# A change to a kernel

A Trainium2 kernel in raw Bass. Each change is traced through the code before it is run; then its result is given, and at the end why.

## The inputs

From the reference program:

~~~python
D_MODEL = 2048
BATCH = 1
SEQ = 256
DEPTH = 2
PLE_DIM = 256
EPS = 1e-6
QBLK = 128
NEG_INF = -1e30
BIG = 1e6
NSA_HEADS = 8
NSA_KV = 2
NSA_GROUP = NSA_HEADS // NSA_KV
NSA_HD = 128
CMP_STRIDE = 16
CMP_LEN = 2 * CMP_STRIDE
SEL_LEN = 64
SEL_TOPK = 16
WIN = 512
N_BRANCH = 3
DIFF_HEADS = 8
DIFF_QK = 64
DIFF_V = 2 * DIFF_QK
A_Q = NSA_HEADS * NSA_HD
A_KV = NSA_KV * NSA_HD
A_GATE = NSA_HEADS * N_BRANCH
B_QK = DIFF_HEADS * 2 * DIFF_QK
B_V = DIFF_HEADS * DIFF_V
ATTN_IN = A_Q + 6 * A_KV + A_GATE + 2 * B_QK + B_V
MIX_OUT = A_Q + B_V
LRU_W = D_MODEL
LRU_BLOCKS = 8
LRU_BW = LRU_W // LRU_BLOCKS
CONV_W = 4
LRU_C = 8.0
D_FF = -(-8 * D_MODEL // (3 * 256)) * 256
N_ATTN = (DEPTH + 1) // 2
N_REC = DEPTH // 2
kernel_name = "hybrid_nsa_diff_rglru_trunk"
~~~

The reference program's inputs, by name, type and shape:

~~~text
x: float32 [1, 256, 2048]
p: float32 [2, 1, 256, 256]
g_mix: float32 [2, 2048]
g_ffn: float32 [2, 2048]
g_ple: float32 [2, 2048]
g_final: float32 [2048]
w_in_attn: float32 [1, 2048, 5656]
cmp_pe_k: float32 [1, 32, 128]
cmp_w1_k: float32 [1, 32, 128, 128]
cmp_w2_k: float32 [1, 128, 128]
cmp_pe_v: float32 [1, 32, 128]
cmp_w1_v: float32 [1, 32, 128, 128]
cmp_w2_v: float32 [1, 128, 128]
diff_lq1: float32 [1, 64]
diff_lk1: float32 [1, 64]
diff_lq2: float32 [1, 64]
diff_lk2: float32 [1, 64]
diff_subln: float32 [1, 8, 128]
w_out_attn: float32 [1, 2048, 2048]
w_in_rec: float32 [1, 2048, 4096]
conv_w: float32 [1, 4, 2048]
conv_b: float32 [1, 2048]
lru_wa: float32 [1, 8, 256, 256]
lru_ba: float32 [1, 2048]
lru_wx: float32 [1, 8, 256, 256]
lru_bx: float32 [1, 2048]
lru_lambda: float32 [1, 2048]
w_out_rec: float32 [1, 2048, 2048]
w_ffn_gate: float32 [2, 2048, 5632]
w_ffn_up: float32 [2, 2048, 5632]
w_ffn_down: float32 [2, 5632, 2048]
w_ple_proj: float32 [2, 256, 2048]
w_ple_gate: float32 [2, 2048, 2048]
~~~

## The kernel

This version passes the check below. Parts that the changes do not touch are left out, as marked.

~~~python
from contextlib import ExitStack
import math
import numpy as np
import concourse.bass as bass
from concourse import mybir
F32 = mybir.dt.float32
F32R = mybir.dt.float32r
BF16 = mybir.dt.bfloat16
ALU = mybir.AluOpType
ACT = mybir.ActivationFunctionType
AX_X = mybir.AxisListType.X
P = 128
NT = 2
S = NT * P
D = 2048
KD = D // P
DFF = 5632
KF = DFF // P
CW = 512
# ... lines 20 to 22 left out
HEADS = 8
KVG = 4
HD = 128
NCMP = 15
CSTR = 16
DQK = 64
Q_A, KV_A, G_A = 0, 1024, 2560
Q_B, K_B, V_B = 2584, 3608, 4632
NGATE = 24
NEG = -1e30
BIGF = 3e38
LAM_INIT = 0.8 - 0.6 * math.exp(-0.3 * 0)
LRU_C = 8.0
NBLK = 8
XPAD = 260
W1_AT = [("gkvc", 1), ("kvsw", 0)]
START_BANKS = (4, 2)
FINAL = ((("v", 0, 1024), ("v", 1024, 2048)),
         (("v", 0, 512), ("a", 1280, 1664), ("v", 512, 1280), ("a", 1664, 2048)))
WARM_UP = (6, 6)
X_PARTS = (0, 256, 512, 1024, 1536, 2048)
START_ORDER = [("x", 0), ("w", 0), ("x", 1), ("w", 1)]
START_ORDER += [(kind, n) for n in range(2, 8) for kind in "wx"]
# ... lines 46 to 51 stand in the diff
        self.moved = moved
class Phase:
    def __init__(self, name, pairs, slots, kinds, src, cols, weight, first_turn=None, loop=False,
                 gain=None, dst=None, norm=None, stat=None):
        self.name, self.pairs, self.slots, self.kinds = name, pairs, slots, kinds
        self.src, self.cols, self.weight, self.loop = src, cols, weight, loop
        self.first_turn = first_turn
        self.gain, self.dst = gain, dst
        self.norm = norm
        self.stat = stat
def build_phases():
    resid = Kind("resid", "v", 2, True, moved=3)
    ph = []
    def attn(name, kinds, cols, first=False, slots=(8, 8)):
        ph.append(Phase(name, 1, slots, kinds, "B", cols, ("w_in_attn", "w_in_attn"),
                        first_turn=first, norm=0))
    qk = Kind("qk", "a", 2)
    vb = Kind("vb", "v")
    attn("qa", (qk, qk), (Q_A, Q_A + CW), first=True)
    attn("gkvc", (Kind("gates", "v", 2), Kind("kvc", "v", 2)), (G_A, KV_A), slots=(4, 8))
    attn("kvsw", (Kind("kvs", "v", 1), Kind("kvw", "v", 1)), (KV_A + CW, KV_A + 2 * CW))
    attn("qk0", (qk, qk), (Q_B, K_B))
    attn("qk1", (qk, qk), (Q_B + CW, K_B + CW))
    attn("vb", (vb, vb), (V_B, V_B + CW))
    for layer in range(2):
        if layer:
            ph.append(Phase("xb", 2, (8, 8), (Kind("xb", "v", 2),) * 2, "B", (0, CW),
                            ("w_in_rec",) * 2, first_turn=True, norm=3))
            ph.append(Phase("yb", 2, (8, 8), (Kind("yb", "a", 2),) * 2, "B", (D, D + CW),
# ... lines 81 to 84 left out
        ph.append(Phase(f"ffn{layer}", 11, (8, 8), (Kind("gate", "a"), Kind("up", "v", moved=11)), "A",
                        (0, 0), (f"w_gate{layer}", f"w_up{layer}"), first_turn=True, loop=True,
# ... lines 87 to 97 left out
    for p in ph:
        if p.name == "out0":
            turn, hi = turn + 8, hi + 8
        p.slot0, p.v0, p.turn0, p.hi0 = slot, dict(va), turn, hi
        p.per_slot = sum(p.slots)
        p.move0 = move
        p.turns, p.his = turn_no(p, p.pairs, 0) - turn, hi_no(p, p.pairs, 0) - hi
        p.per_v = {e: sum(k.evac == e for k in p.kinds) for e in "va"}
        slot += p.per_slot * p.pairs
        turn += p.turns
        hi += p.his
        move += sum(k.moved for k in p.kinds) if p.loop else p.kinds[0].moved
        for e in "va":
            va[e] += p.per_v[e] * p.pairs
    for a, b in zip([None] + ph[:-1], ph):
        b.before = a
    return ph
def slot_no(p, i, r, j):
    return i * p.per_slot + (p.slot0 + r * p.slots[0] + j)
def chunk_end(p, i, r):
    return slot_no(p, i, r, p.slots[r])
def evac_no(p, i, r):
    e = p.kinds[r].evac
    before = sum(k.evac == e for k in p.kinds[:r])
    return e, i * p.per_v[e] + (p.v0[e] + before + 1)
# ... lines 123 to 130 stand in the diff
    return p.turn0 + sum(banks_of(p, *c) for c in chunks_before(p, i, r))
def hi_no(p, i, r):
    return p.hi0 + sum(banks_of(p, *c) for c in chunks_before(p, i, r) if p.kinds[c[1]].split)
def moves_before(p, i, r):
    return i + p.move0 if p.loop else p.move0 + min(2 * i + r, p.kinds[r].moved)
def move_no(p, i, r):
    return moves_before(p, i, r) + 1
def two_before(p, i, r):
    if isinstance(i, int) and i == 0:
        return (p.before, p.before.pairs - 1, r) if p.before else None
    return (p, i - 1, r)
def slot_shape(p, r, j):
    if is_proj(p, j):
        return 0, 2, 0, CW
    if p.slots[r] == 4:
        return 4 * j, 4, 0, NGATE
    return 2 * j, 2, 0, CW
def is_last(p, i, r):
    return p.name == "ple1" and isinstance(i, int) and (i, r) == (1, 1)
def turn_slot(q, i, r):
    return 1 if q.name == "out1" and isinstance(i, int) and (i, r) == (0, 0) else 3
# ... lines 152 to 172 left out
def unit_at(t, lag):
    return AT_UNIT.index(t - lag) if t - lag in AT_UNIT else None
def trunk(nc, x, p, g_mix, g_ffn, g_ple, g_final, w_in_attn, cmp_pe_k, cmp_w1_k, cmp_w2_k,
# ... lines 176 to 181 left out
    with ctx:
# ... lines 183 to 198 left out
        stage = put("stage", [NT, CW])
# ... lines 200 to 232 left out
        qaT = at("qaT", [HEADS, S], F32, a_off)
# ... lines 234 to 259 left out
        xbT = at("xbT", [KD, XPAD], F32, s_off)
        xc = at("xc", [KD, S], F32, s_off + KD * XPAD * 4)
        yT = at("yT", [KD, S], F32, s_off + KD * XPAD * 4 + KD * S * 4)
        i_t = at("i_t", [2, 2, S], F32, s_off + KD * XPAD * 4 + 2 * KD * S * 4)
        gf = at("gf", [D], F32, s_off)
        fin = at("fin", [NT, D], F32, s_off + 8192)
        ps = ctx.enter_context(nc.psum_tensor("ps", [P, 8, CW], F32))
        TP, EX = 4, 6
        def sem(name):
            return ctx.enter_context(nc.semaphore(name))
        x_in = [sem(f"x_in{c}") for c in range(len(X_PARTS) - 1)]
        vec_in = sem("vec_in")
        p_in = sem("p_in")
        raw_in = [sem(f"raw_in{s}") for s in range(NRING)]
        hi_ready, lo_ready, w_used = sem("hi_ready"), sem("lo_ready"), sem("w_used")
        evac = {"v": sem("evac_v"), "a": sem("evac_a")}
        turned, turn_hi, turn_used = sem("turned"), sem("turn_hi"), sem("turn_used")
        tiles_turned, tiles_hi, tiles_ready = sem("tiles_turned"), sem("tiles_hi"), sem("tiles_ready")
        consts, ident_ready, gmix_in = sem("consts"), sem("ident_ready"), sem("gmix_in")
        pool_step = sem("pool_step")
        vrow_clear = sem("vrow_clear")
        sg_ready = sem("sg_ready")
        vec_turned, vec_ready = sem("vec_turned"), sem("vec_ready")
        p_turned, p_hi, p_ready = sem("p_turned"), sem("p_hi"), sem("p_ready")
        gcol_ready = sem("gcol_ready")
# ... lines 285 to 290 stand in the diff
        kz_clear = sem("kz_clear")
        scored, softmin, expd, prob_ready = sem("scored"), sem("softmin"), sem("expd"), sem("prob_ready")
        pT_made, pT_ready, pv_done, o_done = sem("pT_made"), sem("pT_ready"), sem("pv_done"), sem("o_done")
        sel_ready, z_clear, z_part, z_copied = (sem("sel_ready"), sem("z_clear"), sem("z_part"), sem("z_copied"))
        cz_ready, z_done, gelu_done, w2_done, kv_cmp = (sem("cz_ready"), sem("z_done"), sem("gelu_done"),
                                                        sem("w2_done"), sem("kv_cmp"))
        c_scored, c_shift, c_exp, c_prob = sem("c_scored"), sem("c_shift"), sem("c_exp"), sem("c_prob")
        c_T, c_Tr, c_pv, c_out = sem("c_T"), sem("c_Tr"), sem("c_pv"), sem("c_out")
        lam_dots, lam_exps = sem("lam_dots"), sem("lam_exps")
        sp_arg, sp_exp = sem("sp_arg"), sem("sp_exp")
        b_sq, b_ms, b_rms, o_ready = sem("b_sq"), sem("b_ms"), sem("b_rms"), sem("o_ready")
        conv_step = sem("conv_step")
        lru_in = [sem(f"lru_in{b}") for b in range(NBLK)]
        r_mm, r_sig, i_used = sem("r_mm"), sem("r_sig"), sem("i_used")
        r_exp, r_m, r_sqrt, r_h, r_hi, r_lo = (sem("r_exp"), sem("r_m"), sem("r_sqrt"), sem("r_h"),
                                               sem("r_hi"), sem("r_lo"))
        coef_ready, r_scan = sem("coef_ready"), sem("r_scan")
        ple_half, fin_part = sem("ple_half"), sem("fin_part")
        last_gate, last_half = sem("last_gate"), sem("last_half")
        gf_in, fin_ready, stored = sem("gf_in"), {"v": sem("fin_ready_v"), "a": sem("fin_ready_a")}, sem("stored")
        W = {"w_in_attn": w_in_attn[0], "w_out_attn": w_out_attn[0], "w_in_rec": w_in_rec[0],
             "w_out_rec": w_out_rec[0]}
# ... lines 313 to 318 left out
        W = {k: v.rearrange("(k p) n -> p k n", p=P) for k, v in W.items()}
# ... lines 320 to 322 left out
        def walk(run_chunk, after):
            prev = None
            for q in phases:
                run_chunk(q, 0, 0, prev)
                run_chunk(q, 0, 1, (q, 0, 0))
                prev = (q, q.pairs - 1, 1)
                if q.loop:
# ... lines 330 to 334 left out
            after(prev)
# ... lines 336 to 341 left out
        def tiles_of(t, c):
            return t[:, slice(4 * c, 4 * c + 4) if isinstance(c, int) else bass.ds(4 * c, 4), :]
        def column(q, i, r):
            return i if q.loop else 2 * i + r
        def finished_at(q, i, r, j, prev):
            c = None
            if j == 0 and prev and prev[0].slots[prev[2]] <= 9:
                c = two_before(q, i, r)
            elif j == 8 and q.slots[r] > 9:
                c = prev
            return c if c is not None and is_moved(*c) else None
# ... lines 353 to 359 left out
        def _(sp):
            def load_slot(q, i, r, j):
# ... lines 362 to 366 left out
                col = q.cols[r] + c0 + i * (CW if q.loop else 2 * CW)
                weight = q.weight[r].replace("gate", "proj") if is_proj(q, j) else q.weight[r]
                src = W[weight][:, k0:k0 + nk, bass.ds(col, w)]
                dst = raw[:, s, 0:nk * w].rearrange("p (k n) -> p k n", k=nk)
                sp.dma_start(dst, src).then_inc(raw_in[s], 16)
# ... lines 372 to 385 left out
            def load_x(n):
                cols = slice(X_PARTS[n], X_PARTS[n + 1])
# ... lines 388 to 394 left out
            def load_positions(kind, j):
                if kind and j == 0:
                    sp.wait_ge(vec_turned, 2)
                l = slice(4 * j, 4 * j + 4)
                sp.dma_start(w1[kind][:, l], (cmp_w1_k, cmp_w1_v)[kind][0][l].rearrange("l d e -> d l e")
                             ).then_inc(w1_in[kind], 16)
            def run_chunk(q, i, r, prev):
                for j in range(q.slots[r]):
                    if q.name == "qa" and r == 0 and j in X_AT:
                        load_x(X_AT[j])
                    load_slot(q, i, r, j)
                    if q.name == "qa" and r == 0 and j in VEC_AT:
                        load_vectors(*VEC_AT[j])
                    if q.name == "xb" and i == 0 and r == 1:
                        load_gates(q, j)
                    if (q.name, r) in W1_AT:
                        load_positions(W1_AT.index((q.name, r)), j)
                if q.name == "qa" and r == 1:
# ... lines 413 to 424 left out
            def after(prev):
# ... lines 426 to 473 left out
        def _(act):
# ... lines 475 to 483 left out
            def evacuate(q, i, r):
                kind = q.kinds[r].name
                if q.kinds[r].evac != "a" and kind != "ple":
                    return
                if not is_last(q, i, r):
                    act.wait_ge(w_used, chunk_end(q, i, r) - (kind == "ple"))
                act.wait_ge(rstd_ready, q.norm + 1)
                for m in range(NT):
                    acc = ps[:, 2 * r + m, :]
                    rs = rstd[:, q.norm, m:m + 1]
                    if kind == "gate":
                        if m == 0 and not (isinstance(i, int) and i == 0):
                            act.wait_ge(tiles_ready, move_no(q, i - 1, 1))
                        elif m == 0:
                            act.wait_ge(tiles_ready, q.move0)
                        ins = nc.scalar.activation(sg[:, m], acc, ACT.Silu, scale=rs)
                    elif kind == "ple":
                        if m == 0 and 2 * i + r > 0:
                            act.wait_ge(evac["v"], evac_no(q, i, r)[1] - 1)
                        if m == 0:
                            act.wait_ge(tiles_ready, moves_before(q, i, r))
                        ins = nc.scalar.activation(sg[:, m], acc, ACT.Sigmoid, scale=rs)
# ... lines 506 to 511 stand in the diff
            def turn_split(dst, k0, t0, gain, bank=4, banks=(0, 1)):
                for b in banks:
                    act.wait_ge(turned, t0 + (b + 1))
                    for f in range(2):
                        o = dst[0][:, k0 + 2 * b + f, :] if isinstance(k0, int) else \
                            dst[0][:, bass.ds(k0 + (2 * b + f), 1), :]
                        src = ps[:, bank + b, f * S:(f + 1) * S]
                        if gain is None:
                            ins = nc.scalar.activation(o, src, ACT.Copy)
                        else:
                            ins = nc.scalar.activation(o, src, ACT.Copy, scale=gain(k0 + 2 * b + f))
                    ins.then_inc(turn_hi, 1)
            def round_tiles(q, i, r):
                c = column(q, i, r)
                hi = X[q.dst][0]
                act.wait_ge(tiles_turned, move_no(q, i, r))
                if q.gain is None:
                    ins = nc.scalar.activation(tiles_of(hi, c), sgT, ACT.Copy)
                else:
                    for k in range(4):
                        ins = nc.scalar.activation(hi[:, 4 * c + k], sgT[:, k], ACT.Copy,
# ... lines 533 to 546 left out
            def aftermath(q, i, r):
                k = q.kinds[r]
                col = column(q, i, r)
                if k.split and banks_of(q, i, r):
                    g = (lambda kt: gain_ap(q.gain, kt)) if q.gain is not None else None
                    turn_split(X[q.dst], 4 * col, turn_no(q, i, r), g)
                if q.stat is not None:
                    done = evac["v"], evac_no(q, i, r)[1]
                    first = (ple_half, 4 * (q.name == "ple1") + col + 1) if k.name == "ple" else done
                    squares(q.stat, col, (first, done))
                    if col == 3:
                        root(q.stat)
            def run_chunk(q, i, r, prev):
                if not prev:
                    return
                in_attention = q.norm == 0 or q.name == "out0"
                for j in range(q.slots[r]):
                    if j == 7 and in_attention:
                        aftermath(*prev)
# ... lines 566 to 568 left out
                    if (c := finished_at(q, i, r, j, prev)) is not None:
                        round_tiles(*c)
                    if j == 1 and prev[0].slots[prev[2]] == 4:
                        aftermath(*two_before(q, i, r))
                    if j == turn_slot(q, i, r) + 4 and not in_attention:
                        aftermath(*prev)
                    if q.norm == 3 or q.name == "out1":
                        griffin(slot_no(q, i, r, j) - NRING - named["xb"].slot0)
                    if q.name == "qa" and j < 2:
# ... lines 578 to 582 left out
                    if q.name == "qa" and j == 2:
                        root(0)
                    if j == 3:
                        evacuate(*prev)
# ... lines 587 to 592 left out
            def after(prev):
                q, i, r = prev
                for m in range(NT):
# ... lines 596 to 599 left out
                    else:
                        act.wait_ge(last_gate, 1)
                        act.wait_ge(evac["v"], evac_no(q, i, r)[1] - 1)
                    nc.scalar.activation(sg[:, m], acc, ACT.Sigmoid, scale=rs).then_inc(sg_ready, 1)
                    nc.scalar.activation(tiny[:, 13 + m:14 + m], ident[:, 0:1], ACT.Sqrt)
                    if m:
                        act.wait_ge(evac["v"], evac_no(q, i, r)[1])
# ... lines 607 to 626 left out
            def attention(t):
# ... lines 628 to 633 left out
                if t == AT_GATES:
                    act.wait_ge(turn_used, turn_no(named["gkvc"], 0, 1))
                    nc.scalar.activation(gates_sb[:], gates_sb[:], ACT.Sigmoid).then_inc(gates_ready, 1)
                if t in AT_ZCOPY:
                    kind = AT_ZCOPY.index(t)
                    act.wait_ge(z_part, kind + 1)
                    act.wait_ge(z_clear, 1)
                    for q in range(NQ):
                        rows = slice(32 * q, 32 * q + 2 * NCMP)
                        ins = nc.scalar.activation(z_q[rows, kind], ps[rows, EX + kind, 0:HD], ACT.Copy)
                    ins.then_inc(z_copied, 1)
                if t - 1 in AT_ZSUM:
                    kind = AT_ZSUM.index(t - 1)
# ... lines 647 to 661 left out
                if (u := unit_at(t, 2)) is not None:
# ... lines 663 to 667 left out
                    else:
                        hd, m = divmod(u - 16, NT)
# ... lines 670 to 688 left out
                if t in AT_NORM:
                    g = AT_NORM.index(t)
# ... lines 691 to 693 left out
                for c in AT_OUT.get(t, ()):
                    turn_split(X["B"], 4 * c, named["out0"].turn0 - 8 + 2 * c,
                               lambda kt: gcol[:, kt:kt + 1])
            def griffin(t):
                n, off = divmod(t - AT_GATE, 4)
                if off == 0 and 0 <= n < NBLK:
# ... lines 700 to 702 left out
                    for g in range(2):
                        for e in range(2):
                            f = 2 * n + e
                            o = xbT[:, f, 0:S] if g == 0 else i_t[:, n % 2, e]
# ... lines 707 to 709 left out
                g, off = divmod(t - AT_EXP, 8)
                if off == 0 and 0 <= g < 4:
                    act.wait_ge(coef_ready, 1)
                    act.wait_ge(r_sig, 2 * g + 2)
                    for f in range(4 * g, 4 * g + 4):
                        nc.scalar.activation(decay[:, f], xbT[:, f, 0:S], ACT.Exp, scale=sp_t[:, 4, f:f + 1])
                        ins = nc.scalar.activation(th[:, f], xbT[:, f, 0:S], ACT.Tanh, scale=sp_t[:, 5, f:f + 1])
                    ins.then_inc(r_exp, 1)
                g, off = divmod(t - AT_SQRT, 8)
                if off == 0 and 0 <= g < 4:
                    act.wait_ge(r_m, g + 1)
                    nc.scalar.activation(xbT[:, 4 * g:4 * g + 4, 0:S], th[:, 4 * g:4 * g + 4], ACT.Sqrt
# ... lines 722 to 732 left out
            for kind, n in START_ORDER:
                if kind == "x":
                    c, b = divmod(n, 2)
                    turn_split(X["B"], 4 * c, 2 * c, lambda kt: gain_ap(0, kt), START_BANKS[c % 2], (b,))
                else:
                    split_slot(named["qa"], 0, 0, n)
            run(act, run_chunk, after)
        @block.vector
        def _(dve):
            steps = 0
            def step(ins):
                nonlocal steps
                steps += 1
                ins.then_inc(dve_step, 1)
                dve.wait_ge(dve_step, steps)
            def split_slot(q, i, r, j):
                t = slot_no(q, i, r, j)
                s = ring_place(t, j)
                _, nk, _, w = slot_shape(q, r, j)
                n = nk * w
                dve.wait_ge(hi_ready, t + 1)
                nc.vector.tensor_tensor(w_lo[:, s, 0:n], raw[:, s, 0:n], w_hi[:, s, 0:n].bitcast(F32),
                                        ALU.subtract).then_inc(lo_ready, 1)
            def evacuate(q, i, r):
                k = q.kinds[r]
                kind = k.name
                if k.evac != "v":
                    return
                dve.wait_ge(w_used, chunk_end(q, i, r))
                if kind in ("gates", "kvc", "kvs", "kvw", "xb") or kind == "up" and isinstance(i, int):
                    dve.wait_ge(turned, turn_no(q, i, r))
                if q.norm is not None and kind != "ple":
                    dve.wait_ge(rstd_ready, q.norm + 1)
                if kind == "gates":
                    nc.vector.tensor_copy(stage[0:NGATE, 0, 0:S], ps[0:NGATE, 2 * r, 0:S]
                                          ).then_inc(evac["v"], 1)
                    return
                if kind == "up":
                    dve.wait_ge(evac["a"], evac_no(q, i, 0)[1])
                if kind == "ple":
                    dve.wait_ge(sg_ready, 4 * (q.name == "ple1") + 2 * i + r + 1)
                for m in range(NT):
                    acc = ps[:, 2 * r + m, :]
                    rs = rstd[:, q.norm, m:m + 1] if q.norm is not None else None
                    if kind == "resid":
                        o = h[:, m, (2 * i + r) * CW:(2 * i + r + 1) * CW]
                        ins = nc.vector.tensor_tensor(o, acc, o, ALU.add)
                    elif kind == "ple":
                        c = 2 * i + r
                        nc.vector.tensor_tensor(stage[:, m], ps[:, EX + m, :], sg[:, m], ALU.mult
                                                ).then_inc(ple_step, 1)
                        dve.wait_ge(ple_step, 8 * (q.name == "ple1") + NT * c + m + 1)
                        o = h[:, m, c * CW:(c + 1) * CW]
                        ins = nc.vector.tensor_tensor(o, o, stage[:, m], ALU.add)
                        if m == 0:
                            ins.then_inc(ple_half, 1)
                    elif kind in ("kvs", "kvw"):
                        which = int(kind == "kvw")
                        nc.vector.tensor_scalar(vtok[:, which, m], acc[:, S:2 * S], rs, None, ALU.mult)
                        ins = nc.vector.tensor_scalar(stage[:, m, 0:S], acc[:, 0:S], rs, None, ALU.mult)
                    elif kind == "up":
                        ins = nc.vector.scalar_tensor_tensor(out=stage[:, m], in0=acc, scalar=rs, in1=sg[:, m],
                                                             op0=ALU.mult, op1=ALU.mult)
                    else:
                        o = {"xb": lambda: stage[:, m],
                             "kvc": lambda: stage[:, m],
                             "vb": lambda: vb_tok[:, m, r * CW:(r + 1) * CW]}[kind]()
                        ins = nc.vector.tensor_scalar(o, acc, rs, None, ALU.mult)
                ins.then_inc(evac["v"], 1)
            def turn_split(dst, k0, h0, gain, bank=4, banks=(0, 1)):
                for b in banks:
                    dve.wait_ge(turn_hi, h0 + (b + 1))
                    for f in range(2):
                        if isinstance(k0, int):
                            hi, lo = (dst[z][:, k0 + 2 * b + f, :] for z in range(2))
                        else:
                            hi, lo = (dst[z][:, bass.ds(k0 + (2 * b + f), 1), :] for z in range(2))
                        src = ps[:, bank + b, f * S:(f + 1) * S]
                        if gain is None:
                            ins = nc.vector.tensor_tensor(lo, src, hi.bitcast(F32), ALU.subtract)
                        else:
                            ins = nc.vector.scalar_tensor_tensor(
                                out=lo, in0=src, scalar=gain(k0 + 2 * b + f), in1=hi.bitcast(F32),
                                op0=ALU.mult, op1=ALU.subtract)
                    ins.then_inc(turn_used, 1)
            def turn_tiles(q, i, r, c):
                dve.wait_ge(evac["v"], evac_no(q, i, r)[1])
                col = column(q, i, r)
                rows = stage[:] if q.loop else h[:, :, col * CW:(col + 1) * CW]
                src = rows.rearrange("p m (k d) -> p k m d", k=4)[:, :, :, 32 * c:32 * c + 32]
                dst = sgT[32 * c:32 * c + 32].rearrange("p k (m t) -> p k m t", m=NT)
                for a in range(4):
# ... lines 825 to 830 stand in the diff
                dve.wait_ge(tiles_hi, move_no(q, i, r))
                if q.gain is None:
                    ins = nc.vector.tensor_tensor(tiles_of(lo, c), sgT, tiles_of(hi, c).bitcast(F32), ALU.subtract)
                else:
                    for k in range(4):
                        ins = nc.vector.scalar_tensor_tensor(
                            out=lo[:, 4 * c + k], in0=sgT[:, k], scalar=gain_ap(q.gain, 4 * c + k),
                            in1=hi[:, 4 * c + k].bitcast(F32), op0=ALU.mult, op1=ALU.subtract)
                ins.then_inc(tiles_ready, 1)
            def mean_square(stat):
                dve.wait_ge(ssq_ready, 4 * NT * (stat + 1))
                step(nc.vector.tensor_reduce(rstd[:, stat], ssq[:, stat], AX_X, ALU.add))
                nc.vector.tensor_scalar(rstd[:, stat], rstd[:, stat], 1.0 / D, EPS, ALU.mult, ALU.add
                                        ).then_inc(ms_ready, 1)
                dve.wait_ge(rms_ready, stat + 1)
                nc.vector.reciprocal(rstd[:, stat], rstd[:, stat]).then_inc(rstd_ready, 1)
                dve.wait_ge(rstd_ready, stat + 1)
            def aftermath(q, i, r):
                k = q.kinds[r]
                col = column(q, i, r)
                t0 = turn_no(q, i, r)
                banks = banks_of(q, i, r)
                if k.split and banks:
                    g = (lambda kt: gain_ap(q.gain, kt)) if q.gain is not None else None
                    turn_split(X[q.dst], 4 * col, hi_no(q, i, r), g)
                elif banks:
                    for b in range(banks):
                        dve.wait_ge(turned, t0 + b + 1)
                        if k.name == "gates":
                            nc.vector.tensor_scalar(gates_sb[:, b], ps[:, TP + (t0 + b) % 2, 0:NGATE],
                                                    rstd[:, 0, b:b + 1], None, ALU.mult).then_inc(turn_used, 1)
                            continue
                        src = ps[:, TP + (t0 + b) % 2, :].rearrange("p (f t) -> p f t", f=2)
                        c = 4 * r + 2 * b
                        g = 4 * (q.name == "qk1") + 2 * b
                        if k.name == "qk" and q.name != "qa" and r == 1:
                            for z, rows in enumerate((slice(0, DQK), slice(DQK, P))):
                                ins = nc.vector.tensor_copy(kz_pair(g)[rows, :, z, :], src[rows])
                            ins.then_inc(turn_used, 1)
                            continue
                        o = {"qa": lambda: qaT[:, c:c + 2],
                             "qk0": lambda: qbT[:, g:g + 2], "qk1": lambda: qbT[:, g:g + 2],
                             "gkvc": lambda: cmpT[:, 2 * b:2 * b + 2], "kvsw": lambda: kT[:, r],
# ... lines 874 to 885 stand in the diff
                    for f in range(4 * c, 4 * c + 4):
                        src = xbT[:, f, 3 - tap:3 - tap + S]
                        w = vecT[:, 1, 16 * (3 - tap) + f:16 * (3 - tap) + f + 1]
                        if tap == 0:
                            ins = nc.vector.tensor_scalar(xc[:, f], src, w, vecT[:, 1, 64 + f:65 + f],
                                                          ALU.mult, ALU.add)
                        else:
                            ins = nc.vector.scalar_tensor_tensor(out=xc[:, f], in0=src, scalar=w, in1=xc[:, f],
                                                                 op0=ALU.mult, op1=ALU.add)
                    ins.then_inc(conv_step, 1)
            def run_chunk(q, i, r, prev):
                if not prev:
                    return
                in_attention = q.norm == 0 or q.name == "out0"
                for j in range(q.slots[r]):
                    if j == 7 and in_attention:
                        aftermath(*prev)
                    if in_attention:
                        attention(slot_no(q, i, r, j) - NRING)
                    split_slot(q, i, r, j)
                    if j == 1 and prev[0].slots[prev[2]] == 4:
                        aftermath(*two_before(q, i, r))
                    if j == turn_slot(q, i, r) + 4 and not in_attention:
                        aftermath(*prev)
                    if q.name == "ple1" and i == 1 and r == 1 and 4 <= j < 7:
                        final_gain(j - 4)
                    if q.norm == 3 or q.name == "out1":
# ... lines 913 to 920 stand in the diff
                        split_tiles(*c)
                    if q.name == "ffn0" and isinstance(i, int) and r == 0 and j == 1:
                        dve.wait_ge(p_hi, 1)
                        for layer in range(2):
                            ins = nc.vector.tensor_tensor(
                                pT_lo[:, layer], ps[:, EX + layer, :].rearrange("p (k t) -> p k t", k=2),
                                pT_hi[:, layer].bitcast(F32), ALU.subtract)
                        ins.then_inc(p_ready, 1)
                if q.name == "xb" and i == 0 and r == 0:
                    dve.wait_ge(turned, named["xb"].turn0)
                    nc.vector.memset(xbT[:, :, 0:3], 0.0).then_inc(conv_step, 1)
                    dve.wait_ge(conv_step, 1)
            def after(prev):
                q, i, r = prev
                n, c, stat = evac_no(q, i, r)[1], 3, q.stat
                cols = slice(c * CW, (c + 1) * CW)
                for m in range(NT):
                    if m:
                        dve.wait_ge(w_used, chunk_end(q, i, r))
                    else:
                        dve.wait_ge(last_half, 1)
                    dve.wait_ge(sg_ready, 8 + m)
                    nc.vector.tensor_tensor(stage[:, m], ps[:, EX + m, :], sg[:, m], ALU.mult).then_inc(ple_step, 1)
                    dve.wait_ge(ple_step, 8 + NT * c + m + 1)
                    ins = nc.vector.tensor_tensor(h[:, m, cols], h[:, m, cols], stage[:, m], ALU.add)
                    if m:
                        ins.then_inc(evac["v"], 1)
                        dve.wait_ge(evac["v"], n)
# ... lines 949 to 965 left out
            def final_gain(c):
                cols = slice(c * CW, (c + 1) * CW)
                if c == 0:
                    dve.wait_ge(gf_in, 16)
                dve.wait_ge(evac["v"], evac_no(named["ple1"], c // 2, c % 2)[1])
# ... lines 971 to 1008 left out
            def window_halves(kind):
                dve.wait_ge(turn_used, named["kvsw"].turn0)
                for half in range(2):
                    for g in range(2):
                        src = cmpT[:, 2 * kind + g, CSTR * half:CSTR * half + NCMP * CSTR]
                        pe_l = vecT[:, 2, 32 * kind + CSTR * half:32 * kind + CSTR * (half + 1)]
                        ins = nc.vector.tensor_tensor(
                            cz[kind][:, half, g].rearrange("p (n l) -> p n l", l=CSTR),
                            src.rearrange("p (n l) -> p n l", l=CSTR),
# ... lines 1018 to 1044 left out
            def compressed_out(b):
                dve.wait_ge(c_pv, b + 1)
                for a in range(4):
                    mh = 4 * b + a
                    m, hd = divmod(mh, HEADS)
# ... lines 1050 to 1112 left out
            def attention(t):
# ... lines 1114 to 1151 left out
                if t in AT_NORM:
                    norm_heads(AT_NORM.index(t))
                for c in AT_OUT.get(t, ()):
                    turn_split(X["B"], 4 * c, named["out0"].hi0 - 8 + 2 * c, lambda kt: gcol[:, kt:kt + 1])
            def griffin(t):
                n, off = divmod(t - AT_GATE - 1, 4)
                if off == 0 and 0 <= n < NBLK:
                    dve.wait_ge(r_sig, n + 1)
                    x2 = xc[:, 2 * n:2 * n + 2]
                    nc.vector.tensor_tensor(x2, x2, i_t[:, n % 2], ALU.mult).then_inc(i_used, 1)
                g, off = divmod(t - AT_SQRT, 8)
                t4 = slice(4 * g, 4 * g + 4)
                if off == 0 and 0 <= g < 4:
                    dve.wait_ge(r_exp, g + 1)
                    step(nc.vector.tensor_tensor(xbT[:, t4, 0:S], decay[:, t4], decay[:, t4], ALU.mult))
                    nc.vector.scalar_tensor_tensor(out=th[:, t4], in0=xbT[:, t4, 0:S], scalar=1.0, in1=th[:, t4],
                                                   op0=ALU.add, op1=ALU.mult).then_inc(r_m, 1)
                g, off = divmod(t - AT_SCAN, 8)
                t4 = slice(4 * g, 4 * g + 4)
                if off == 0 and 0 <= g < 4:
                    dve.wait_ge(r_sqrt, g + 1)
                    dve.wait_ge(i_used, 2 * g + 2)
                    step(nc.vector.tensor_tensor(xc[:, t4], xbT[:, t4, 0:S], xc[:, t4], ALU.mult))
                    for f in range(4 * g, 4 * g + 4):
                        ins = nc.vector.tensor_tensor_scan(xbT[:, f, 0:S], decay[:, f], xc[:, f], 0.0,
                                                           ALU.mult, ALU.add)
                    ins.then_inc(r_scan, 1)
                if t in AT_PROD:
# ... lines 1180 to 1186 stand in the diff
                    t4 = slice(4 * g, 4 * g + 4)
                    dve.wait_ge(r_hi, g + 1)
                    nc.vector.tensor_tensor(X["B"][1][:, t4], xc[:, t4], X["B"][0][:, t4].bitcast(F32),
                                            ALU.subtract).then_inc(r_lo, 1)
            dve.wait_ge(vec_turned, 1)
            nc.vector.tensor_copy(vecT[:, 0, 0:32], ps[:, EX, 0:32]).then_inc(vec_ready, 1)
            dve.wait_ge(vec_ready, 1)
            for kind, n in START_ORDER:
                if kind == "x":
                    c, b = divmod(n, 2)
                    turn_split(X["B"], 4 * c, 2 * c, lambda kt: gain_ap(0, kt), START_BANKS[c % 2], (b,))
                else:
                    split_slot(named["qa"], 0, 0, n)
            dve.wait_ge(vec_turned, 2)
            nc.vector.tensor_copy(vecT[:].rearrange("p a b -> p (a b)")[:, 32:3 * P],
                                  ps[:, EX + 1, 32:3 * P]).then_inc(vec_ready, 1)
            dve.wait_ge(vec_ready, 2)
            dve.wait_ge(consts, 1)
            run(dve, run_chunk, after)
        @block.tensor
        def _(pe):
# ... lines 1208 to 1212 left out
            def transpose4(src, t0, tiles=4, first=None):
                if units_turned:
                    pe.wait_ge(pT_ready, units_turned)
                for f in range(tiles):
                    b = f // 2
                    if f % 2 == 0 and first is not None:
                        if t0 + b >= 4:
                            pe.wait_ge(turn_used, t0 + (b - 3))
                    elif f % 2 == 0:
                        pe.wait_ge(turn_used, t0 + (b - 1))
                    for m in range(NT):
                        bank = (t0 + b) % 2 if isinstance(t0, int) else b
                        o = ps[:, (TP + bank) if first is None else (first + b), (f % 2) * S + m * P:(f % 2) * S + (m + 1) * P]
                        ins = nc.tensor.transpose(o, src(m, f), ident[:])
                    if f % 2 == 1:
                        ins.then_inc(turned, 1)
            def multiply_slot(q, i, r, j, rows=range(NT)):
# ... lines 1230 to 1233 left out
                if j == 0:
                    pre = two_before(q, i, r)
                    if pre:
                        e, n = evac_no(*pre)
                        pe.wait_ge(evac[e], n)
                ple_p = is_proj(q, j)
                if ple_p:
                    pe.wait_ge(p_ready, 1)
                    if 2 * i + r:
                        pe.wait_ge(evac["v"], evac_no(q, i, r)[1] - 1)
                    layer = int(q.name[3])
                    xh, xl = pT_hi[:, layer], pT_lo[:, layer]
                else:
                    xh, xl = X[q.src]
                if q.first_turn and isinstance(i, int) and i == 0 and r == 0 and not ple_p:
                    if q.name == "out1":
                        pe.wait_ge(r_lo, j // 2 + 1)
                    elif q.before and (c := maker(q.before, (2 * j + 1) // 4)) and is_moved(*c):
                        pe.wait_ge(tiles_ready, move_no(*c))
                    elif q.before and q.name != "out0":
                        pe.wait_ge(turn_used, turn_no(*c) + j % 2 + 1)
                    else:
                        pe.wait_ge(turn_used, src_turn0(q) + bank_of_ktile(q, j) + 1)
                nkt = 2 if ple_p else (KF if q.src == "H" else KD)
                if q.kinds[r].name == "gates":
                    o = ps[0:NGATE, 2 * r, 0:S]
                    for k in range(k0, k0 + nk):
                        wk = slice((k - k0) * w, (k - k0 + 1) * w)
# ... lines 1262 to 1266 left out
                for m in rows:
                    o = ps[:, EX + m if ple_p else 2 * r + m, c0:c0 + w]
                    for k in range(k0, k0 + nk):
                        tok = slice(m * P, (m + 1) * P)
                        wk = slice((k - k0) * w, (k - k0 + 1) * w)
# ... lines 1272 to 1275 left out
                if NT - 1 in rows:
# ... lines 1277 to 1281 left out
            def turn(q, i, r):
                nonlocal banks_turned
                k = q.kinds[r]
                if not banks_of(q, i, r):
                    return
                e, n = evac_no(q, i, r)
                pe.wait_ge(evac[e], n)
                t0 = turn_no(q, i, r)
                banks_turned = t0 + k.banks
                if k.name == "gates":
                    for m in range(NT):
                        pe.wait_ge(turn_used, t0 + m - 1)
                        nc.tensor.transpose(ps[:, TP + (t0 + m) % 2, 0:NGATE], stage[0:NGATE, 0, m * P:(m + 1) * P],
# ... lines 1295 to 1298 left out
                else:
                    transpose4(lambda m, f: stage[:, m, f * P:(f + 1) * P], t0, tiles=2 * k.banks)
            def run_chunk(q, i, r, prev):
# ... lines 1302 to 1307 left out
                for j in () if late else range(0 if prev else 6, q.slots[r]):
                    multiply_slot(q, i, r, j)
                    if prev and j == turn_slot(q, i, r):
                        turn(*prev)
                    if q.norm == 0 or q.name == "out0":
                        attention(slot_no(q, i, r, j))
                    if q.norm == 3 or q.name == "out1":
                        griffin(slot_no(q, i, r, j) - named["xb"].slot0)
# ... lines 1316 to 1325 left out
            def after(prev):
                turn(*prev)
# ... lines 1328 to 1350 left out
            def compressed_scores(m):
                pe.wait_ge(kv_cmp, 1)
                for hd in range(HEADS):
                    mh = HEADS * m + hd
                    ins = nc.tensor.matmul(ps[:, EX + 1, 16 * mh:16 * mh + NCMP], qaT[:, hd, m * P:(m + 1) * P],
# ... lines 1356 to 1375 left out
            def score_unit(u):
# ... lines 1377 to 1380 left out
                if u in (0, 16, 24):
                    pe.wait_ge(turn_used, banks_turned)
                if u >= 16:
                    pe.wait_ge(kz_clear, 8)
                    hd, m = divmod(u - 16, NT)
# ... lines 1386 to 1390 left out
                for m, cols in enumerate(unit_parts(u)):
                    ins = nc.tensor.matmul(ps[:, EX, cols], qaT[:, u % HEADS, m * P:(m + 1) * P],
# ... lines 1393 to 1395 left out
            def turn_unit(u):
# ... lines 1397 to 1399 left out
                pe.wait_ge(turn_used, banks_turned)
# ... lines 1401 to 1406 left out
            def value_unit(v):
# ... lines 1408 to 1413 left out
                else:
# ... lines 1415 to 1417 left out
                    pe.wait_ge(evac["v"], named["vb"].v0["v"] + (v - 16) // 4 + 1)
# ... lines 1419 to 1429 left out
            def attention(t):
# ... lines 1431 to 1453 left out
                for c in AT_OUT.get(t, ()):
# ... lines 1455 to 1457 left out
                    t0 = named["out0"].turn0 - 8 + 2 * c
                    transpose4(lambda m, f: o_all[:, m, c * CW + f * P:c * CW + (f + 1) * P], t0)
                    banks_turned = t0 + 2
            def griffin(t):
                n, off = divmod(t - AT_GATE, 4)
# ... lines 1463 to 1468 left out
                else:
                    pe.wait_ge(evac["v"], named["xb"].v0["v"])
# ... lines 1471 to 1489 left out
            for j in range(6):
                multiply_slot(named["qa"], 0, 0, j)
# ... lines 1492 to 1498 left out
def unit_parts(u):
    if u < 16:
        return slice(0, P), slice(P, 3 * P)
    n = P * (u % NT + 1)
    return slice(0, n), slice(n, 2 * n)
# ... lines 1504 to 1512 left out
def src_turn0(q):
    return 0 if q.name == "qa" else q.turn0 - 8
def maker(p, c):
    return (p, c, 1) if p.loop else (p, *divmod(c, 2))
# ... lines 1517 to 1539 left out
~~~

## The check

Each version is built for the chip and then run in the instruction-level simulator with its race detector on. The run must end, and the outputs must be finite and agree with the reference within bounds. A version can fail by a data race, a semaphore race, a deadlock, NaN or inf, wrong values, a read of memory that it has not written, or a refusal by the build. The simulator fills memory that was never written with NaN and refuses most reads of bytes that still belong to an earlier tile.

## Change 1, to the kernel above

~~~diff
--- before.py
+++ after.py
@@ -46,6 +46,7 @@
 X_AT = {0: 0, 1: 1, 2: 2, 4: 3, 5: 4}
 VEC_AT = {4: (0, 2), 5: (2, 4), 6: (4, 7), 7: (7, 10)}
 PERIOD = 256
+TURNED_IN_PLACE = [("qa", 0), ("qa", 1), ("xb", 0), ("xb", 1), ("yb", 2)]
 class Kind:
     def __init__(self, name, evac, banks=0, split=False, moved=0):
         self.name, self.evac, self.banks, self.split = name, evac, banks, split
@@ -123,8 +124,15 @@
 def is_moved(p, i, r):
     k = p.kinds[r]
     return k.moved > 0 if p.loop else 2 * i + r < k.moved
+def place_no(p, i, r):
+    key = (p.name, 2 * i + r) if not p.loop else None
+    return TURNED_IN_PLACE.index(key) + 1 if key in TURNED_IN_PLACE else 0
+def places_before(p, c):
+    order = {"qa": 0, "xb": 1, "yb": 2}
+    return sum((order[n], k) < (order.get(p.name, 0 if p.name == "qa" else 1), c if p.name in order else 0)
+               for n, k in TURNED_IN_PLACE)
 def banks_of(p, i, r):
-    return 0 if is_moved(p, i, r) else p.kinds[r].banks
+    return 0 if is_moved(p, i, r) or place_no(p, i, r) else p.kinds[r].banks
 def chunks_before(p, i, r):
     return [] if p.loop else [divmod(c, 2) for c in range(2 * i + r)]
 def turn_no(p, i, r):
@@ -285,6 +293,7 @@
         ssq_ready, ms_ready, rms_ready, rstd_ready = (sem("ssq_ready"), sem("ms_ready"),
                                                       sem("rms_ready"), sem("rstd_ready"))
         dve_step = sem("dve_step")
+        placed = sem("placed")
         ple_step = sem("ple_step")
         w1_in, w2_in, lam_in_sem = [sem("w1_in_k"), sem("w1_in_v")], sem("w2_in"), sem("lam_in")
         gates_ready = sem("gates_ready")
@@ -506,6 +515,7 @@
                     else:
                         if m == 0:
                             act.wait_ge(turned, turn_no(q, i, r))
+                            act.wait_ge(placed, places_before(q, 2 * i + r))
                         ins = nc.scalar.activation(stage[:, m], acc, ACT.Copy if kind == "qk" else
                                                    ACT.Gelu_apprx_tanh, scale=rs)
                 ins.then_inc(sg_ready if kind == "ple" else evac["a"], 1)
@@ -825,6 +835,21 @@
                     ins = nc.vector.transpose(dst[:, :, :, 32 * a:32 * a + 32], src[32 * a:32 * a + 32])
                 if c == 3:
                     ins.then_inc(tiles_turned, 1)
+            def turn_in_place(q, i, r, c):
+                dve.wait_ge(evac[q.kinds[r].evac], evac_no(q, i, r)[1])
+                col = 4 * (2 * i + r)
+                rows = slice(32 * c, 32 * c + 32)
+                src = stage[:].rearrange("p m (k d) -> p k m d", k=4)[:, :, :, 32 * c:32 * c + 32]
+                for a in range(4):
+                    o = {"qa": lambda: qaT[rows, col:col + 4, :],
+                         "xb": lambda: xbT[rows, col:col + 4, 3:3 + S],
+                         "yb": lambda: yT[rows, col:col + 4, :]}[q.name]()
+                    ins = nc.vector.transpose(
+                        o.rearrange("p k (m t) -> p k m t", m=NT)[:, :, :, 32 * a:32 * a + 32], src[32 * a:32 * a + 32])
+                if c == 3:
+                    ins.then_inc(placed, 1)
+                    if q.name == "xb":
+                        conv(2 * i + r)
             def split_tiles(q, i, r):
                 c = column(q, i, r)
                 hi, lo = X[q.dst]
@@ -874,12 +899,16 @@
                              "xb": lambda: xbT[:, 8 * i + c:8 * i + c + 2, 3:3 + S],
                              "yb": lambda: yT[:, 8 * i + c:8 * i + c + 2]}[q.name]()
                         nc.vector.tensor_copy(o, src).then_inc(turn_used, 1)
-                if k.name == "xb":
+                if k.name == "xb" and not place_no(q, i, r):
                     conv(2 * i + r)
                 if q.stat is not None and col == 3:
                     mean_square(q.stat)
             def conv(c):
-                dve.wait_ge(turn_used, named["xb"].turn0 + 2 * c + 2)
+                i, r = divmod(c, 2)
+                if place_no(named["xb"], i, r):
+                    dve.wait_ge(placed, place_no(named["xb"], i, r))
+                else:
+                    dve.wait_ge(turn_used, turn_no(named["xb"], i, r) + 2)
                 for tap in range(4):
                     if tap:
                         dve.wait_ge(conv_step, 1 + 4 * c + tap)
@@ -913,8 +942,12 @@
                         griffin(slot_no(q, i, r, j) - NRING - named["xb"].slot0)
                     if q.name == "qa" and j == 2:
                         mean_square(0)
+                    if j < 4 and q.name == "gkvc" and r == 1:
+                        turn_in_place(*two_before(q, i, r), j)
                     if j == 3:
                         evacuate(*prev)
+                    if 4 <= j < 8 and place_no(*prev):
+                        turn_in_place(*prev, j - 4)
                     if 4 <= j < 8 and is_moved(*prev):
                         turn_tiles(*prev, j - 4)
                     if (c := finished_at(q, i, r, j - 1, prev)) is not None:
@@ -1180,7 +1213,10 @@
                     g = AT_PROD[t]
                     t4 = slice(4 * g, 4 * g + 4)
                     dve.wait_ge(r_scan, g + 1)
-                    dve.wait_ge(turn_used, named["yb"].turn0 + 2 * (g + 1))
+                    if place_no(named["yb"], *divmod(g, 2)):
+                        dve.wait_ge(placed, place_no(named["yb"], *divmod(g, 2)))
+                    else:
+                        dve.wait_ge(turn_used, turn_no(named["yb"], *divmod(g, 2)) + 2)
                     nc.vector.tensor_tensor(xc[:, t4], xbT[:, t4, 0:S], yT[:, t4], ALU.mult).then_inc(r_h, 1)
                 if t in AT_SPLIT:
                     g = AT_SPLIT[t]
~~~

### Trace

1. Hunks in order, no judgement yet.
- `TURNED_IN_PLACE`: five chunks, qa 0 and 1, xb 0 and 1, yb 2.
- `place_no`, `places_before`, `banks_of`: the listed chunks get 0 PSUM turn banks, so `turn_no`, `turn0` and `turns` shift.
- New semaphore `placed`.
- ACT `evacuate` (qk, yb): an extra wait on `placed` before `stage` is written.
- `turn_in_place`: DVE transposes `stage` into `qaT`, `xbT` or `yT`; it increments `placed` and, for xb, calls `conv`.
- `aftermath` and `conv`: conv moves for placed chunks, with a new wait.
- DVE `run_chunk`: two call sites.
- `AT_PROD`: new wait for `yT`.

2. Numbering. `place_no` gives qa0=1, qa1=2, xb0=3, xb1=4, yb2=5. DVE program order is qa, then xb, then yb, so the n-th increment of `placed` belongs to place n. Only DVE increments it, once per chunk at `c == 3`, and nothing clears it. Each value therefore has one meaning.

3. `places_before` on ACT. qa0 has key (0,0) and waits 0. qa1 has (0,1) and waits 1. qk0 and qk1 have (1,0), so xb's (1,0) is not below it, giving 2. yb0 to yb2 give 4, since (2,2)<(2,2) is false, and yb3 gives 5. Each is exactly the number of placements that read `stage` before that write.

4. Turn counts. Is the sum consistent? `p.turns` uses the same `banks_of` as `turn_no`: qa falls from 4 to 0, xb from 8 to 4, yb from 8 to 6. PE `turn` returns on `if not banks_of(q, i, r)`, and both `aftermath` functions test banks, so no side counts a turn that another skips. All reductions are even, so `TP + (t0 + b) % 2` keeps its parity.
The x turns take numbers 0 to 7 in banks 4,5 / 2,3 / 4,5 / 2,3. If qa starts at 8, gates take turn 8 in bank 4 after `turn_used` ≥ 7; turn 4, the last user of bank 4, is covered. The first value of `turn` is in left-out lines.

5. qa0. In DVE's chunk (qa,0,1), `evacuate` at j=3 returns since evac is "a"; j=4..7 run `turn_in_place` with c=0..3. Each waits `evac["a"]` for qa0, so the ACT write of `stage` has landed. ACT evacuates qa1 in gkvc r=0 at j=3, waiting `placed` ≥ 1. DVE needs nothing from ACT past qa r=1, so there is no cycle.

6. qa1. gkvc r=0 has 4 slots, so `4 <= j < 8` never fires there. The other site runs in gkvc r=1, j=0..3, on `two_before(gkvc,0,1)` = (qa,0,1). ACT wrote it during gkvc r=0, whose splits DVE has already issued. At j=3 the c=3 transposes precede `evacuate(*prev)`, which copies gates into `stage[0:NGATE, 0, 0:S]`.
Is that overwrite ordered? The gates wait is `w_used`, `turned` and `rstd_ready`, not `placed`. Both accesses are on DVE. The Trainium skill's PSUM page gives DVE a strict FIFO, and its VectorE page says the next op does not start until the pipeline empties; that page's warning is for a read after a write. Here the earlier instruction reads and the later one writes, and the overlapping read, a=0, has a=1..3 behind it. The order holds.

7. Operands. For qa1, c=3, a=0: src is `stage[0:32, ...]`, columns 96:128 of each k, seen as [32,4,2,32]; dst is `qaT[96:128, 4:8, :]` as [32,4,2,32], tokens 0:32 of each m. Row d of head k at token t lands at partition d, which is what transpose and copy gave before. Columns 4..7 lie within HEADS=8. xb uses `col` 0 or 4 with offset 3, so columns 3..258 of XPAD=260. yb2 uses 8..11 of 16. The chunk offset equals the old `8 * i + 4 * r`. The src pattern is the one `turn_tiles` uses; the xbT output has k stride 260, so three free dims, no more than that source has. Offsets are 4-byte aligned.

8. Readers of `qaT`. PE formerly reached it through `turn_used`. Does any wait still cover it? `compressed_scores` waits `kv_cmp`. That needs the compressed windows, and `window_halves` waits `turn_used` ≥ `named["kvsw"].turn0`, which the DVE copies of kvc raise. On the DVE queue those copies follow both qa placements: place qa1 ends at gkvc r=1 j=3, and kvc is copied in the next chunk. `score_unit(0)` waits `turn_used` ≥ `banks_turned`, again after gkvc. The order comes through the in-order DVE.

9. xb. xb0 is evacuated by DVE in xb(0,1) at j=3 and placed at j=4..7. `conv(0)` then waits `placed` ≥ 3 before reading; the pad columns were cleared and `conv_step` reached 1 at the end of xb(0,0). The four taps wait 2, 3 and 4 as before. xb1 is placed in xb(1,0); `conv(1)` waits 4 and `conv_step` from 6. Its write of `stage` follows `conv(0)`'s wait. xb2 goes through PE: `turn_no(xb,1,0)` = turn0, and `conv(2)` waits turn0+2; `conv(3)` waits turn0+4. `aftermath` skips conv only for placed chunks, so each conv runs once, in order 0..3.

10. Aliased space. `xbT` and `yT` overlay older buffers. `turn_in_place` waits for the evacuation, which waits `w_used` at the chunk's end, and PE matmuls complete in order; older matmul readers are done, as they were when the PE transpose stood in between.

11. yb2. ACT evacuates it in yb(1,1) at j=3, with `turned` ≥ yb.turn0+4. DVE places it at j=4..7. yb3's ACT write waits `placed` ≥ 5, and its PE turn takes numbers turn0+4 and +5. In `AT_PROD`, g=0,1,3 wait turn0+2, +4, +6, and g=2 waits `placed` 5, all correct totals.

12. Could DVE wait on itself? At j=7, `griffin` runs before `turn_in_place(…, 3)`, whereas the old `aftermath` ran before `griffin`. A product g=2 placed at or before yb(1,1) j=7, or a gate wait landing exactly on conv's step, would block DVE. `AT_PROD` and `AT_GATE` are in left-out lines, so this remains open; product 3 needs yb3 and can only come in out1, from j=5.

13. Weighing. Counts, shapes and stage order close. The riskiest new access is the gates write over `stage` after the qa1 transposes, closed by DVE order at j=3. The residue is unseen griffin timing and unseen waits. The forecast is a pass, with a hang as the likeliest failure.

Verdict before the run: it passes the check (chance of passing: 74 in 100).

### Result

The version failed with a data race.

~~~text
RaceCondition: Single-core race (core 0)
WRITE(stage_53) without proper synchronization with prior op READ(stage_53) which is DVE instruction #95, but this WRITE is only synchronized with DVE instructions through #93.
Prior Instruction I-4211 : DVE StreamTranspose wait:S[evac_a]>=2 out=[dt.float32@qaT_85_set+1024:[[2048, 32], [128, 8], [1, 32]]] in=[dt.float32@stage_53_set:[[1024, 32], [128, 4], [512, 2], [1, 32]]] 
Current Instruction I-4239 : DVE TensorCopy wait:S[rstd_ready]>=1 out=[dt.float32@stage_53_set:[[1024, 24], [1, 256]]] in=[dt.float32@ps_set:[[4096, 24], [1, 256]]]  update:S[evac_v]++1
~~~

## Trying a fix

The prior op, DVE #95 (I-4211), is the qa1 `turn_in_place` transpose with c=0, a=0: it waits `evac_a` >= 2, reads `stage` partitions 0 to 31 and writes `qaT` from element 4 * 256 = 1024. The current op, I-4239, is the gates copy into `stage[0:NGATE, 0, 0:S]`, known synchronized with DVE only through #93. In gkvc r=1, slots j=0 to 3 issue the transposes, then `evacuate(*prev)` issues the copy at j=3. Its waits, `w_used`, `turned` and `rstd_ready`, cover none of them; step 6 wrongly took queue order for completion. The added call site set this off. The repair must wait for placement 2, whose increment follows c=3, before the copy. The xb placements need no like wait: `conv(0)` and `conv(1)` wait `placed` 3 and 4 before later `stage` writes.

~~~diff
--- before.py
+++ after.py
@@ -775,4 +775,5 @@
                     dve.wait_ge(rstd_ready, q.norm + 1)
                 if kind == "gates":
+                    dve.wait_ge(placed, place_no(named["qa"], 0, 1))
                     nc.vector.tensor_copy(stage[0:NGATE, 0, 0:S], ps[0:NGATE, 2 * r, 0:S]
                                           ).then_inc(evac["v"], 1)
~~~

`place_no` gives 2 for qa1, and the second increment of `placed` sits on the last of its sixteen transposes, already issued on the same queue. The wait therefore covers every read of `stage` before the gates copy and cannot block DVE on itself. No count changes. What remains is a fault hidden behind this one: the left-out griffin slots and waits may meet the later `conv` or the yb2 placement in the wrong order. A pass is likelier. Chance of passing: 77 in 100.

The patched version passed the check.

The run confirms that waiting for placement 2 before the gates copy removes the race and lets the program end, which also settles the feared griffin hang for this check; the patched version was not run on a chip. It cures the reported fault with one DVE wait and keeps all five placements. The wait makes explicit an order that the Trainium skill's VectorE model already gives this pair on a chip, so by that model it serves the check alone. The printed code shows no second place to mend.

## Why change 1 failed

The message sets the deciding rule: DVE queue order does not count as synchronization. Before the change PE read qa1's `stage`, and `dve.wait_ge(turned, turn_no(q, i, r))` covered that. With qa's banks now 0, that count no longer includes any reader of qa.

Chip, not run: the Trainium skill's VectorE model would order this pair. The last transposes start their output in quadrant 3 (`qaT[96:128]`), the copy in quadrant 0, so the copy is held until every earlier Vector instruction finishes. By that model only the checker objects.

The trace in hindsight. Step 6 found the exact pair and asked the right question, then closed it: "The order holds." It assumed that the detector accepts DVE program order for a write after a read. It also cited the drain as general, although that VectorE page says an instruction that is not held starts earlier; the held test on quadrants 3 and 0 was never made. Step 13 repeated the claim when it called the gates write "closed by DVE order at j=3".

The printed code pointed the other way. `step` makes DVE wait on its own `dve_step`, and `turn_tiles`' reads of `stage` are followed in `split_tiles` by a wait on `tiles_hi`. Step 3 checked `places_before` for ACT's writes only; the same question for DVE's gates write has no answering wait.

Step 8 leaned on DVE order for `qaT` too, but there PE waits for an increment on a later DVE copy (`kv_cmp`, `turn_used`); in the patched version the gates wait for `placed` ≥ 2 also precedes the kvc copies. Step 12 left a griffin hang open. The patched version keeps that placement, and its run ended.

To carry over. When a buffer's reader moves from PE to DVE, look before every later DVE write of that buffer for an explicit drain or a wait that the new reads must precede, such as one on a semaphore that they raise or through another engine that waited for them. Under this race detector, program order on the DVE queue did not order a write after a read.
